# A change to a kernel

A Trainium2 kernel in Tile. Each change is traced through the code before it is run; then its result is given, and at the end why.

## The inputs

From the reference program:

~~~python
D_MODEL = 1024
BATCH = 1
SEQ = 256
DEPTH = 2
N_MEM = 256
HEAD_DIM = 64
N_MEM_HEADS = 4
MEM_WIDTH = N_MEM_HEADS * HEAD_DIM
CONV_WIDTH = D_MODEL - MEM_WIDTH
CONV_K = 3
N_Q_HEADS = CONV_WIDTH // HEAD_DIM
N_KV_HEADS = 4
GROUP = N_Q_HEADS // N_KV_HEADS
Q_WIDTH = N_Q_HEADS * HEAD_DIM
KV_WIDTH = N_KV_HEADS * HEAD_DIM
A_PROJ = 3 * CONV_WIDTH + MEM_WIDTH
B_PROJ = Q_WIDTH + MEM_WIDTH
WINDOW = 128
BLOCK = 128
REL_BUCKETS = 32
REL_MAX_DIST = 128
D_FF = ((8 * D_MODEL + 3 * 256 - 1) // (3 * 256)) * 256
N_A = DEPTH // 2
N_B = DEPTH - N_A
EPS = 1e-5
N_MIXERS = 2
N_ML_LAYERS = (DEPTH + 1) // 2
N_NSA_LAYERS = DEPTH // 2
RMS_EPS = 1e-6
LN_EPS = 1e-6
NEG_INF = -1e30
ML_INNER = 2 * D_MODEL
ML_HEADS = 4
ML_DH = ML_INNER // ML_HEADS
ML_CONV = 4
ML_QKV_BLK = 4
ML_NBLK = ML_INNER // ML_QKV_BLK
ML_CHUNK = 64
NSA_HEADS = 16
NSA_GROUPS = 4
NSA_HPG = NSA_HEADS // NSA_GROUPS
NSA_DK = 64
NSA_DV = 64
NSA_INNER = NSA_HEADS * NSA_DV
ROPE_DIM = NSA_DK // 4
def setup_inputs(seed=0):
    out = dict(first_inputs(seed))
    for name, value in second_inputs(seed + 1).items():
        if name != "x":
            out[name + "_2"] = value
    return out
def setup_inputs(seed=0):
    import zlib
    import numpy as np
    out = dict(_drawn_inputs(seed))
    spreads = {}
    factors = {'kv_norm': 3.934,
     'b_sinks': 6.75,
     'mem_norm': 7.967,
     'ml_conv_b_2': 3.077,
     'ml_ln_w_2': 5.395,
     'ml_skip_2': 8.0,
     'nsa_norm_2': 8.0,
     'nsa_b_gate_2': 8.0,
     'nsa_cmp_pe_2': 4.659,
     'final_norm_2': 2.957}
    for name, (base, spread) in spreads.items():
        noise = np.random.default_rng([zlib.crc32(name.encode()), seed]).standard_normal(out[name].shape)
        drawn = base * np.exp(spread * noise) if base else spread * noise
        out[name] = __import__('jax').numpy.asarray(drawn.astype(out[name].dtype))
    for name, factor in factors.items():
        out[name] = (out[name] * factor).astype(out[name].dtype)
    return out
~~~

## The kernel

This version passes the check below. Parts that the changes do not touch are left out, as marked.

~~~python
from contextlib import ExitStack
import numpy as np
import concourse.bass as bass
import concourse.tile as tile
from concourse import mybir
from concourse.masks import make_identity
from concourse._compat import with_exitstack
F32 = mybir.dt.float32
F32R = mybir.dt.float32r
I32 = mybir.dt.int32
AF = mybir.ActivationFunctionType
OP = mybir.AluOpType
AX = mybir.AxisListType
P = 128
S = 256
D = 1024
NEG = -1.0e30
WARM = 10
RSQ_B = -(0.5 ** (1.0 / 3))
RSQ_A = -((-0.375 * RSQ_B) ** 0.2)
RSQ_GUESS = int(0x5F3759DF + (np.log2(-RSQ_A) - 0.01) * 2 ** 23) - 2 ** 31
def _blocks(name, layer, cols):
    return [(name, layer, np.asarray(cols[i:i + P])) for i in range(0, len(cols), P)]
def _phase_a(blocks):
    out = [("grp", blocks[:4], i) for i in range(4)]
    out += [("blk", b, 0) for b in blocks[4:]]
    return out
def _phase_b(name, layer, nk, rows=None):
    rows = np.arange(nk * P) if rows is None else rows
    out = []
    for h in range(2):
        for i in range(nk // 2):
            out.append(("row", (name, layer, rows[i * 256:(i + 1) * 256],
                                np.arange(512 * h, 512 * h + 512)), i))
    return out
ML_Z_AFTER = ()
OUT_ORDER = [6, 7, 0, 1, 2, 3, 4, 5]
def _phase_k(name, order):
    return [("rowk", (name, 0, k), 0) for k in order]
def _a_in_blocks():
# ... lines 41 to 45 left out
    for i in range(2):
        out.append(q[i]); kinds.append(("q", i))
    out += [c[0], u[0], b[0]]; kinds += [("c", 0), ("u", 0), ("b", 0)]
    for i in range(1, 6):
# ... lines 50 to 52 left out
def _ffn_blocks(layer):
    g = _blocks("w_gate", layer, np.arange(2816))
    u = _blocks("w_up", layer, np.arange(2816))
    out, kinds = [], []
    for i in range(22):
        out += [g[i], u[i]]
        kinds += [("g", i), ("u", i)]
    return out, kinds
def _swa_blocks():
    k = _blocks("w_kv", None, np.arange(256))
    q = _blocks("b_w_q", 0, np.arange(768))
    m = _blocks("b_w_q", 0, np.arange(768, 1024))
    first = m + q[0:2], [("m", 0), ("m", 1), ("q", 0), ("q", 1)]
    return first, (k, [("k", 0), ("k", 1)]), (q[2:], [("q", i) for i in range(2, 6)])
def _ml_blocks():
    x = _blocks("ml_w_in_2", 0, np.arange(2048))
    z = _blocks("ml_w_in_2", 0, np.arange(2048, 4096))
    out, kinds = [], []
    nz = 0
    for i in range(16):
        out.append(x[i]); kinds.append(("x", i))
        if i in ML_Z_AFTER:
            out.append(z[nz]); kinds.append(("z", nz))
            nz += 1
    return out + z[nz:], kinds + [("z", i) for i in range(nz, 16)]
def _nsa_gate_cols():
    h, b = np.meshgrid(np.arange(16), np.arange(3), indexing="xy")
    return (3584 + 3 * h + b).reshape(-1)
def _nsa_blocks():
    def f(a, n):
        return _blocks("nsa_w_in_2", 0, np.arange(a, a + n))
    q, kc, vc = f(0, 1024), f(1024, 256), f(1280, 256)
    ks, kw, z = f(1536, 256), f(2048, 256), f(2560, 1024)
    gate = [("nsa_w_in_2", 0, _nsa_gate_cols())]
    first = kc + vc + ks + kw + gate
    k1 = [(n, i) for n in ("kc", "vc", "ks", "kw") for i in range(2)] + [("g", 0)]
    rest, k2 = [], []
    for i in range(8):
        rest += [q[i], z[i]]
        k2 += [("q", i), ("z", i)]
    return (first, k1), (rest, k2)
def stream():
    out = []
    mk = [("w_mem_kv", l, np.arange(128 * b, 128 * b + 128)) for l in range(2) for b in range(2)]
    out += [("grp", mk, i) for i in range(4)]
    out += [("row2", "w_mem_kv", i) for i in range(4)]
    out += _phase_a(_a_in_blocks()[0])
    out += _phase_b("a_w_out", 0, 8)
    out += _phase_a(_ffn_blocks(0)[0]) + _phase_b("w_down", 0, 22)
    first, kk, rest = _swa_blocks()
    out += _phase_a(first[0])
    out += [("blk", b, 0) for b in kk[0]]
    out += [("row", ("w_kv", None, np.arange(i * 256, i * 256 + 256), np.arange(256, 512)), i)
            for i in range(4)]
    out += [("blk", b, 0) for b in rest[0]]
    out += _phase_k("b_w_out", OUT_ORDER)
    out += _phase_a(_ffn_blocks(1)[0]) + _phase_b("w_down", 1, 22)
    out += _phase_a(_ml_blocks()[0])
    out += _phase_k("ml_w_out_2", range(16))
    first, rest = _nsa_blocks()
    out += _phase_a(first[0])
    vcols = np.concatenate([np.arange(1792, 2048), np.arange(2304, 2560)])
    out += [("row", ("nsa_w_in_2", 0, np.arange(i * 256, i * 256 + 256), vcols), i) for i in range(4)]
    out += [("blk", b, 0) for b in rest[0]]
    out += _phase_k("nsa_w_out_2", range(8))
    return out
# ... lines 119 to 121 left out
    def mat(name, layer):
        a = inputs[name]
        return a if layer is None else a[layer]
# ... lines 125 to 148 left out
_SM = {}
# ... lines 150 to 156 left out
NSM = _n
NGAIN = 72
def lay_small(inputs):
    sm = np.zeros((P, NSM), np.float32)
    def put(name, a):
        o, w = _SM[name]
        a = a.reshape(a.shape[0], -1)
        sm[:a.shape[0], o:o + w] = a
    def feat(v):
        return v.reshape(-1, P).T
# ... lines 167 to 193 left out
def lay_band(rel_bias):
    qi = np.arange(P)[:, None]
    kj = np.arange(2 * P)[None, :]
    dist = qi + P - kj
    ok = (dist >= 0) & (dist < 128)
    dd = np.clip(dist, 1, 127).astype(np.float32)
    large = 16 + (np.log(dd / np.float32(16)) / np.float32(np.log(8.0)) * np.float32(16)).astype(np.int32)
    bucket = np.where(dist < 16, np.clip(dist, 0, 15), np.minimum(large, 31))
    band = np.full((P, 12, 2 * P), NEG, np.float32)
    band.transpose(0, 2, 1)[ok] = rel_bias[bucket[ok]]
    return band
# ... lines 205 to 218 left out
def kernel_body(ctx, tc, ws, xn, memn, small, band, rope, gfin, gfin2,
# ... lines 220 to 225 left out
    def dbg(name, ap):
        if dump is not None and name in dump:
            nc.sync.dma_start(dump[name], ap)
    const = ctx.enter_context(tc.tile_pool(name="const", bufs=1))
    wp = ctx.enter_context(tc.tile_pool(name="wp", bufs=4))
    big = ctx.enter_context(tc.tile_pool(name="big", bufs=1))
    cp = ctx.enter_context(tc.tile_pool(name="cp", bufs=64))
    wk = ctx.enter_context(tc.tile_pool(name="wk", bufs=2))
    sm = ctx.enter_context(tc.tile_pool(name="sm", bufs=8))
    dr = ctx.enter_context(tc.tile_pool(name="dr", bufs=1, space=bass.MemoryType.DRAM))
    ps = ctx.enter_context(tc.tile_pool(name="ps", bufs=1, space=bass.MemoryType.PSUM))
    def bank(tag, name, bufs):
        return ps.tile([P, 512], F32, tag=tag, name=name, bufs=bufs)
    def acc(name="acc"):
        return bank("acc", name, 4)
    def trb(name="trb"):
        return bank("tr", name, 2)
    def att(name="att"):
        return bank("att", name, 2)
    def chunk(name, dt=F32):
        return cp.tile([P, 260], dt, tag="c", name=name)[:, :S]
    def col(name, w=1):
        return sm.tile([P, w], F32, tag="s%d" % w, name=name)
    def load_w(halves=None):
        t = cur[0]
        cur[0] += 1
        raw = wp.tile([P, 1024], F32, tag="raw", name="raw")
        hi = wp.tile([P, 1024], F32R, tag="hi", name="hi")
        lo = wp.tile([P, 1024], F32R, tag="lo", name="lo")
        for s in ([slice(0, 512), slice(512, 1024)] if halves else [slice(0, 1024)]):
            wdma[0] = nc.sync.dma_start(raw[:, s], ws[t][:, s])
            nc.scalar.activation(hi[:, s], raw[:, s], AF.Copy)
            nc.vector.tensor_tensor(lo[:, s], raw[:, s], hi[:, s], op=OP.subtract)
            if halves and s.start == 0:
                halves()
        return specs[t][0], hi, lo
    def load(dst, src):
        with tc.issue_after(wdma[0].ins):
            nc.sync.dma_start(dst, src)
    smt = const.tile([P, NSM], F32, name="smt")
    def sv(name, i=0, n=1, rows=P):
        o = _SM[name][0]
        return smt[:rows, o + i:o + i + n]
    nc.sync.dma_start(smt[:, :NGAIN], small[:, :NGAIN])
    x = [big.tile([P, D], F32, tag="x%d" % tt, name="x%d" % tt) for tt in range(2)]
    mn = [[cp.tile([P, 260], F32, tag="c", name="memn")[:, :S] for _ in range(4)] for tt in range(2)]
    def load_mem(q):
        for tt in range(2):
            nc.sync.dma_start(mn[tt][q], memn[tt * P:(tt + 1) * P, q * S:(q + 1) * S])
    load_mem(0)
    ident = const.tile([P, P], F32, name="ident")
    make_identity(nc, ident)
    def split(src, name, gain=None):
        hi = chunk(name + "h", F32R)
        lo = chunk(name + "l", F32R)
        if gain is None:
            nc.scalar.activation(hi, src, AF.Copy)
            nc.vector.tensor_tensor(lo, src, hi, op=OP.subtract)
        else:
            nc.scalar.activation(hi, src, AF.Copy, scale=gain)
            nc.vector.scalar_tensor_tensor(lo, src, gain, hi, op0=OP.mult, op1=OP.subtract)
        return hi, lo
    def xt_pair():
        hi = big.tile([P, 8, S], F32R, tag="xth", name="xth", bufs=2)
        lo = big.tile([P, 8, S], F32R, tag="xtl", name="xtl", bufs=2)
        return hi, lo
    def split_into(parts):
        for hi, lo, src, gain in parts:
            nc.scalar.activation(hi, src, AF.Copy, scale=gain)
        for hi, lo, src, gain in parts:
            nc.vector.scalar_tensor_tensor(lo, src, gain, hi, op0=OP.mult, op1=OP.subtract)
    def transpose_x(src, tt, half, todo):
        pt = trb("xtp")
        for c in range(4):
            kc = 4 * half + c
            nc.tensor.transpose(pt[:, c * P:(c + 1) * P], src[:, kc * P:(kc + 1) * P], ident)
        s = slice(tt * P, (tt + 1) * P)
        split_into([(pair[0][:, 4 * half + c, s], pair[1][:, 4 * half + c, s], pt[:, c * P:(c + 1) * P],
                     gain[:, 4 * half + c:4 * half + c + 1]) for pair, gain in todo for c in range(4)])
    def sumsq(src, half, ss, scale=1.0):
        junk = cp.tile([P, 512], mybir.dt.bfloat16, tag="c", name="junk")
        nc.scalar.activation(junk, src[:, 512 * half:512 * half + 512], AF.Square, scale=scale,
                             accum_out=ss[:, half:half + 1])
    def rsqrt(v):
        r, t = col("rst"), col("rtm")
        nc.vector.tensor_scalar(r.bitcast(I32), v.bitcast(I32), -0.5, float(RSQ_GUESS),
                                op0=OP.mult, op1=OP.add)
        nc.vector.scalar_tensor_tensor(t, r, v, r, op0=OP.mult, op1=OP.mult)
        nc.vector.scalar_tensor_tensor(t, t, -10.0 / 3 * RSQ_A ** 2, t, op0=OP.add, op1=OP.mult)
        nc.vector.scalar_tensor_tensor(r, t, 5 * RSQ_A ** 4, r, op0=OP.add, op1=OP.mult)
        nc.vector.scalar_tensor_tensor(t, r, v, r, op0=OP.mult, op1=OP.mult)
        nc.vector.scalar_tensor_tensor(r, t, -3 * RSQ_B ** 2, r, op0=OP.add, op1=OP.mult)
        return r
    def mean(ss, eps):
        v = col("var")
        nc.vector.tensor_tensor(v, ss[:, 0:1], ss[:, 1:2], op=OP.add)
        nc.vector.tensor_scalar(v, v, 1.0 / D, eps, op0=OP.mult, op1=OP.add)
        return v
    def bcast_row(cols2, scale8=False):
        pt = trb("rbp")
        for tt in range(2):
            nc.tensor.transpose(pt[:, tt * P:(tt + 1) * P], cols2[tt].to_broadcast([P, P]), ident)
        rb = wk.tile([P, S], F32, tag="rb", name="rb", bufs=2)
        nc.scalar.activation(rb, pt[:, :S], AF.Copy)
        rb8 = None
        if scale8:
            rb8 = wk.tile([P, S], F32, tag="rb8", name="rb8", bufs=2)
            nc.scalar.activation(rb8, pt[:, :S], AF.Copy, scale=0.125)
        return rb, rb8
    def mm3(o, lh, ll, rh, rl, start, stop):
        nc.tensor.matmul(o, lh, rh, start=start, stop=False)
        nc.tensor.matmul(o, lh, rl, start=False, stop=False)
        nc.tensor.matmul(o, ll, rh, start=False, stop=stop)
    jobs = []
    width = [3]
    def tick():
        for g in list(jobs[:width[0]]):
            try:
                next(g)
            except StopIteration:
                jobs.remove(g)
    def drain_to(done):
        while not done():
            tick()
    def proj_a(pair, kinds, evac):
        accs = [acc() for _ in range(4)]
        for i in range(4):
            kind, hi, lo = load_w()
            assert kind == "grp"
            for k2 in range(2):
                kc = 2 * i + k2
                for b in range(4):
                    o = (k2 * 4 + b) * P
                    mm3(accs[b][:, :S], hi[:, o:o + P], lo[:, o:o + P], pair[0][:, kc], pair[1][:, kc],
                        kc == 0, kc == 7)
        for b in range(4):
            evac(kinds[b], accs[b][:, :S])
        proj_blk(pair, kinds[4:6], evac, att)
        proj_blk(pair, kinds[6:], evac)
    def proj_blk(pair, kinds, evac, bank=acc):
        for kd in kinds:
            kind, hi, lo = load_w()
            assert kind == "blk"
            a = bank()
            for kc in range(8):
                mm3(a[:, :S], hi[:, kc * P:kc * P + P], lo[:, kc * P:kc * P + P],
                    pair[0][:, kc], pair[1][:, kc], kc == 0, kc == 7)
            evac(kd, a[:, :S])
            tick()
    def proj_nat(lhs, n, ntile, evac, tail):
        accs = [acc() for _ in range(2)]
        tiles = []
        for i in range(ntile):
            tiles.append(load_w())
        def one(i, tt):
            _, hi, lo = tiles[i]
            for k2 in range(2):
                kc = 2 * i + k2
                lh, ll = lhs(kc)
                o = k2 * 512
                s = slice(tt * P, tt * P + P)
                nc.tensor.matmul(accs[tt][:, :n], lh[:, s], hi[:, o:o + n], start=kc == 0, stop=False)
                nc.tensor.matmul(accs[tt][:, :n], lh[:, s], lo[:, o:o + n], start=False, stop=False)
                nc.tensor.matmul(accs[tt][:, :n], ll[:, s], hi[:, o:o + n], start=False,
                                 stop=kc == 2 * ntile - 1)
# ... lines 391 to 394 left out
        for tt in range(2):
# ... lines 396 to 398 left out
    def residual(lhs, ntile, after, r=None):
        for h in range(2):
            def ev(tt, p, h=h):
                xs = x[tt][:, 512 * h:512 * h + 512]
                if r is None:
                    nc.vector.tensor_tensor(xs, p, xs, op=OP.add)
                else:
                    nc.vector.scalar_tensor_tensor(xs, p, r[tt], xs, op0=OP.mult, op1=OP.add)
                after(tt, h)
            proj_nat(lhs, 512, ntile, ev, min(2, ntile))
    def residual_k(lhs, order, after, tail=2):
        accs = [[acc() for _ in range(2)] for _ in range(2)]
        late = []
        n = len(order)
        for m, kc in enumerate(order):
            drain_to(lambda: lhs[kc] is not None)
            kind, hi, lo = load_w()
            assert kind == "rowk"
            def one(tt, h, m=m, kc=kc, hi=hi, lo=lo):
                s = slice(tt * P, tt * P + P)
                c = slice(512 * h, 512 * h + 512)
                o = accs[tt][h]
                nc.tensor.matmul(o, lhs[kc][0][:, s], hi[:, c], start=m == 0, stop=False)
                nc.tensor.matmul(o, lhs[kc][0][:, s], lo[:, c], start=False, stop=False)
                nc.tensor.matmul(o, lhs[kc][1][:, s], hi[:, c], start=False, stop=m == n - 1)
            if m < n - tail:
                for tt in range(2):
                    for h in range(2):
                        one(tt, h)
                tick()
            else:
                late.append(one)
        for tt in range(2):
            for h in range(2):
                for one in late:
                    one(tt, h)
                xs = x[tt][:, 512 * h:512 * h + 512]
                nc.vector.tensor_tensor(xs, accs[tt][h], xs, op=OP.add)
                after(tt, h)
    class Norm:
        def __init__(self, gain, eps, scale8=False, gain2=None, final=False):
            self.eps, self.scale8, self.final = eps, scale8, final
            self.pair = xt_pair()
            self.todo = [(self.pair, gain)]
            if gain2 is not None:
                self.pair2 = xt_pair()
                self.todo.append((self.pair2, gain2))
            self.ss = [col("ss", 2) for _ in range(2)]
            self.ss2 = [col("ss", 2) for _ in range(2)]
            self.r = [None, None]
            self.v = [None, None]
# ... lines 450 to 470 left out
        def scale_x(self):
            for tt in range(2):
                nc.vector.tensor_scalar(x[tt], x[tt], rsqrt(self.v[tt]), None, op0=OP.mult)
    mpair = xt_pair()
    mss = [col("ss", 4) for _ in range(2)]
    def mem_transpose(q):
        pt = trb("mtp")
        for kc in range(2):
            for tt in range(2):
                o = kc * S + tt * P
                nc.tensor.transpose(pt[:, o:o + P], mn[tt][q][:, kc * P:(kc + 1) * P], ident)
        return pt
    def mem_split(q, pt):
        split_into([(mpair[0][:, 2 * q + kc], mpair[1][:, 2 * q + kc], pt[:, kc * S:(kc + 1) * S],
                     sv("mem_norm", 2 * q + kc)) for kc in range(2)])
    def mem_stats():
        out = []
        for tt in range(2):
            for q in range(4):
                junk = cp.tile([P, 512], mybir.dt.bfloat16, tag="c", name="junk")
                nc.scalar.activation(junk[:, :S], mn[tt][q], AF.Square, accum_out=mss[tt][:, q:q + 1])
            v = col("var")
            nc.vector.tensor_reduce(v, mss[tt], axis=AX.X, op=OP.add)
            nc.vector.tensor_scalar(v, v, 1.0 / D, 1e-5, op0=OP.mult, op1=OP.add)
            out.append(rsqrt(v))
        return out
    MK = [[None, None], [None, None]]
    def ev_mk(kd, p):
        l, b = kd
        t = [chunk("mk") for _ in range(2)]
        for hh in range(2):
            s = slice(64 * hh, 64 * hh + 64)
            o = slice(64 - 64 * hh, 128 - 64 * hh)
            nc.gpsimd.memset(t[hh][o], 0.0)
            nc.vector.tensor_tensor(t[hh][s], p[s], mrb[s], op=OP.mult)
        MK[l][b] = t
    accs = [acc() for _ in range(4)]
    def mem_keys(i, hi, lo):
        for k2 in range(2):
            kc = 2 * i + k2
            for b in range(4):
                o = (k2 * 4 + b) * P
                mm3(accs[b][:, :S], hi[:, o:o + P], lo[:, o:o + P], mpair[0][:, kc], mpair[1][:, kc],
                    kc == 0, kc == 7)
# ... lines 515 to 532 left out
        for tt in range(2):
            nc.sync.dma_start(x[tt], xn[tt * P:(tt + 1) * P])
        mr = mem_stats()
    mrb, _ = bcast_row(mr)
    for b in range(4):
        ev_mk((b // 2, b % 2), accs[b][:, :S])
    MV = {}
    def ev_mv(tt, p):
        for l in range(2):
            MV[tt, l] = chunk("mv")
            nc.scalar.activation(MV[tt, l], p[:, l * S:(l + 1) * S], AF.Copy, scale=mr[tt])
    proj_nat(lambda kc: (mpair[0][:, kc], mpair[1][:, kc]), 512, 4, ev_mv, 0)
    nm0 = Norm(sv("mix0", 0, 8), 1e-5, scale8=True)
    for h in range(2):
        for tt in range(2):
            nm0(tt, h)
    def softmax_tail(pr, sums, extra=None):
        rs = col("rs", 2)
        nc.vector.reciprocal(rs, sums)
        for hh in range(2):
            nc.vector.tensor_scalar(pr[hh], pr[hh], rs[:, hh:hh + 1], None, op0=OP.mult)
    def spread(pr, tt, nkb, pts):
        pt = trb("ptp")
        for kb in range(nkb):
            for hh in range(2):
                o = (kb * 2 + hh) * P
                nc.tensor.transpose(pt[:, o:o + P], pr[hh][:, kb * P:(kb + 1) * P], ident)
        for kb in range(nkb):
            src = pt[:, kb * 256:kb * 256 + 256].rearrange("p (h q) -> p h q", h=2)
            dst = pts[kb]
            if dst.shape[2] == S:
                dst = dst[:, :, tt * P:(tt + 1) * P]
            nc.scalar.activation(dst, src, AF.Copy)
    def wide():
        return wk.tile([P, 2, S], F32, tag="mpt", name="pts", bufs=6)
    def narrow():
        return chunk("ptn").rearrange("p (h q) -> p h q", h=2)
    def mem_attention(qT, l, b, yT):
        prs = []
        for tt in range(2):
            pl = att("mlg")
            mx, sums = col("mx", 2), col("sums", 2)
            pr = [chunk("pr") for _ in range(2)]
            prs.append(pr)
            for hh in range(2):
                nc.tensor.matmul(pl[:, hh * S:(hh + 1) * S], qT[:, tt * P:(tt + 1) * P], MK[l][b][hh],
                                 start=True, stop=True)
            lg = pl.rearrange("p (h k) -> p h k", h=2)
            nc.vector.tensor_reduce(mx, lg, axis=AX.X, op=OP.max, negate=True)
            for hh in range(2):
                nc.scalar.activation(pr[hh], lg[:, hh], AF.Exp, bias=mx[:, hh:hh + 1],
                                     accum_out=sums[:, hh:hh + 1])
            softmax_tail(pr, sums)
            yield
        pts = [wide(), wide()]
        for tt in range(2):
            spread(prs[tt], tt, 2, pts)
            yield
        po = att("mpv")
        for kb in range(2):
            for hh in range(2):
                v = MV[kb, l][:, (2 * b + hh) * 64:(2 * b + hh) * 64 + 64]
                nc.tensor.matmul(po[64 * hh:64 * hh + 64, :S], v, pts[kb][:, hh], start=kb == 0, stop=kb == 1)
        yT[6 + b] = split(po[:, :S], "ym")
    yT = [None] * 8
    tmp = {}
    def ev_a(kd, p):
        k, i = kd
        if k == "q":
            q = chunk("qm")
            nc.vector.tensor_tensor(q, p, nm0.rb8, op=OP.mult)
            jobs.append(mem_attention(q, 0, i, yT))
        elif k == "c":
            c = chunk("cc")
            nc.vector.tensor_tensor(c, p, nm0.rb, op=OP.mult)
            nc.gpsimd.tensor_tensor(c, c, nm0.rb, op=OP.mult)
            tmp["c"] = c
# ... lines 610 to 627 left out
        def ev(kd, p):
            k, i = kd
            t = chunk("ff")
            if k == "g":
                nc.vector.tensor_tensor(t, p, nm.rb, op=OP.mult)
                nc.scalar.activation(t, t, AF.Silu)
                tmp["s"] = t
            else:
                nc.vector.tensor_tensor(t, p, tmp["s"], op=OP.mult)
                gT.append(split(t, "gt"))
# ... lines 638 to 646 left out
    KE = [None] * 4
    KO = [None] * 4
    VN = [None, None]
# ... lines 650 to 670 left out
    nsink = const.tile([P, 12], F32, name="nsink")
    nc.gpsimd.tensor_scalar(nsink, sv("sinks", 0, 12), -1.0, None, op0=OP.mult)
    def swa(i):
        g2 = [(2 * i + hh) // 3 for hh in range(2)]
        prs = []
        for tt in range(2):
# ... lines 677 to 680 left out
            full = [cp.tile([P, 260], F32, tag="c", name="pr") for _ in range(2)]
# ... lines 682 to 695 left out
        pts = [wide(), narrow()]
        for tt in range(2):
# ... lines 698 to 701 left out
        for hh in range(2):
            v = VN[0][:, g2[hh] * 64:g2[hh] * 64 + 64]
            nc.tensor.matmul(po[64 * hh:64 * hh + 64, :S], v, pts[0][:, hh], start=True, stop=False)
        for hh in range(2):
# ... lines 706 to 713 left out
    gft = big.tile([P, D], F32, tag="gf", name="gft", bufs=1)
    load(gft, gfin.to_broadcast([P, D]))
    first, kk, rest = _swa_blocks()
    proj_a(nm1.pair, first[1], ev_b)
    proj_blk(nm1.pair2, kk[1], ev_b)
    def ev_v(tt, p):
        VN[tt] = chunk("vn")
        nc.scalar.activation(VN[tt], p, AF.Copy, scale=nm1.r[tt])
# ... lines 722 to 728 left out
    gml = const.tile([P, 8], F32, name="gml")
    nc.vector.tensor_tensor(gml, sv("fin", 0, 8), sv("mln", 0, 8), op=OP.mult)
    nml = Norm(gml, 1e-5, final=True)
    def w4(name):
        return sv(name, 0, 64).rearrange("p (t i j) -> p t i j", t=4, i=4)
    wif = sv("wif", 0, 384).rearrange("p (s t i g) -> p s t i g", s=3, t=4, i=4)
    AM = const.tile([P, 4, 4, 4], F32, name="am")
    t4 = const.tile([P, 4, 4, 4], F32, name="t4")
# ... lines 737 to 742 left out
    RA = const.tile([P, 16, 4], F32, name="ra")
    dA = dr.tile([4, P, 16], F32, name="da")
    load(dA.rearrange("t n c -> n t c"), AM.rearrange("p t a b -> p t (a b)"))
    load(RA, dA.rearrange("t (k m) (j c) -> (m j) (t k) c", k=4, j=4))
    WF = []
    t8 = const.tile([P, 4, 4, 8], F32, name="t8")
    for s, names in ((0, (("wq", 0), ("wk", 1))), (1, (("wv", 2),))):
        f = const.tile([P, 4, 4, 8], F32, name="f%d" % s)
# ... lines 751 to 759 left out
        d = dr.tile([4, P, 32], F32, name="df%d" % s)
        load(d.rearrange("t n c -> n t c"), f.rearrange("p t j g -> p t (j g)"))
        w = const.tile([P, 16, 32], F32, name="wf%d" % s)
# ... lines 763 to 765 left out
    bmask = const.tile([P, 32], F32, name="bmask")
# ... lines 767 to 771 left out
    def blockdiag(r, c):
        b = chunk("bd")[:, :P]
        nc.gpsimd.tensor_tensor(b.rearrange("p (m j) -> p m j", j=4),
                                bmask.unsqueeze(2).to_broadcast([P, 32, 4]),
                                r[:, c:c + 1, :].to_broadcast([P, 32, 4]), op=OP.mult)
        return b
    sel = const.tile([P, 32], F32, name="sel")
    nc.vector.tensor_reduce(sel, ident.rearrange("p (c r) -> p r c", c=4), axis=AX.X, op=OP.add)
    ones4 = const.tile([4, S], F32, name="ones4")
    nc.gpsimd.memset(ones4, 1.0)
    mskT = const.tile([P, S], F32, name="mskT")
# ... lines 783 to 785 left out
    mskN = const.tile([P, S], F32, name="mskN")
# ... lines 787 to 797 left out
    def ml_head(t):
# ... lines 799 to 806 left out
        for tt in range(2):
# ... lines 808 to 811 left out
            for h in range(2):
                v = cp.tile([P, 260], F32, tag="c", name="vnat")
# ... lines 814 to 828 left out
    def silu2(z):
        th = chunk("th")
        nc.scalar.activation(th, z, AF.Tanh, scale=0.5)
        nc.vector.scalar_tensor_tensor(z, th, 1.0, z, op0=OP.add, op1=OP.mult)
        return z
# ... lines 834 to 861 left out
    RC = const.tile([P, 2, P], F32, name="rc")
    def ml_gates():
# ... lines 864 to 866 left out
        pr = att("gsum")
# ... lines 868 to 885 left out
        nc.scalar.activation(rt[64:68], xf, AF.Exp, scale=-1.0)
        yield
        yield
        pt = trb("rtp")
        for tt in range(2):
            nc.tensor.transpose(pt[:, tt * P:(tt + 1) * P], rt[:, tt * P:(tt + 1) * P], ident)
        nc.scalar.activation(RC, pt[:, :S].rearrange("p (t c) -> p t c", t=2), AF.Copy)
        tmp["gates"] = True
    yml = [None] * 16
    def ml_score(t):
        while "gates" not in tmp:
            yield
        pm = trb("mb")
        for tt in range(2):
            nc.tensor.transpose(pm[:, tt * P:(tt + 1) * P],
# ... lines 901 to 906 left out
        nc.scalar.activation(w1[:, :P], w1[:, :P], AF.Exp, bias=RC[:, 1, t:t + 1])
        yield
        pq = att("qk")
        for c in range(4):
# ... lines 911 to 919 left out
        for tt in range(2):
# ... lines 921 to 926 left out
            st = sm.tile([P, 2, 6], F32, tag="bst", name="bst")
            mv = col("mv", 2)
            full = [cp.tile([P, 260], F32, tag="c", name="hn") for _ in range(2)]
            hn[tt] = [f[:, :256] for f in full]
            rd, den = col("rd"), full[0][:, 256:257]
            for h, n in enumerate((257, 256)):
                nc.scalar.activation(full[h][:, :n], pn[h][:, :n], AF.Copy)
                nc.vector.bn_stats(st[:, h], hn[tt][h])
            nc.vector.bn_aggr(mv, st)
            nc.vector.tensor_scalar(rd, den, -1.0, RC[:, tt, 64 + t:65 + t], op0=OP.mult, op1=OP.max)
            nc.vector.tensor_tensor(rd, den, rd, op=OP.max)
            nc.vector.reciprocal(rd, rd)
            v = col("lv")
            nc.vector.tensor_scalar(v, mv[:, 1:2], rd, rd, op0=OP.mult, op1=OP.mult)
            nc.vector.tensor_scalar(v, v, 1e-6, None, op0=OP.add)
            nc.vector.tensor_tensor(rd, rd, rsqrt(v), op=OP.mult)
            for h in range(2):
                nc.vector.tensor_scalar(hn[tt][h], hn[tt][h], mv[:, 0:1], rd, op0=OP.subtract, op1=OP.mult)
            yield
        for c in range(4 * t, 4 * t + 4):
            nc.scalar.activation(xc[c], xc[c], AF.Copy, scale=sv("mskip", c))
        while sz[4 * t + 3] is None:
            yield
        for hp in range(2):
            pt = trb("htp")
            for ii in range(2):
# ... lines 953 to 962 left out
            for ii, c in enumerate(cs):
                yml[c] = split(ys[ii], "yl")
            yield
    width[0] = 2
    proj_a(nml.pair, _ml_blocks()[1], ev_ml)
    nmn = Norm(sv("nsan", 0, 8), 1e-6, scale8=True)
    residual_k(yml, range(16), nmn)
    dbg("x_ml", x[0])
    w1t = []
    for kv in range(2):
        w1t.append([])
        for m2 in range(8):
            a = chunk("cw1")
            load(a, cw1[:, kv, m2 * 256:m2 * 256 + 256])
            w1t[kv].append(a)
    w2t = const.tile([P, 2, 64], F32, name="w2t")
    load(w2t, cw2)
    rp = const.tile([P, 2, S], F32, name="rp")
    load(rp, rope)
    cmask = const.tile([P, 2, 16], F32, name="cmask")
    nc.gpsimd.memset(cmask, 0.0)
    nc.gpsimd.affine_select(out=cmask, in_=cmask, compare_op=OP.is_ge, fill=NEG, base=-31,
                            pattern=[[P, 2], [-16, 16]], channel_multiplier=1)
    valid = const.tile([P, 1], F32, name="valid")
# ... lines 987 to 989 left out
    KCM = const.tile([P, 4, 2, 16], F32, name="kcm")
    nc.gpsimd.memset(KCM, 0.0)
    VCM = [chunk("vcm") for g in range(4)]
    for g in range(4):
        nc.gpsimd.memset(VCM[g], 0.0)
    KEO = {}
    for br in ("ks", "kw"):
        for g in range(4):
            KEO[br, g] = [chunk("keo"), chunk("keo")]
            nc.gpsimd.memset(KEO[br, g][0][64:128], 0.0)
            nc.gpsimd.memset(KEO[br, g][1][0:64], 0.0)
    kcv = big.tile([P, 8, S], F32, tag="xth", name="kcv", bufs=2)
    KC = {"kc": kcv[:, 0:4], "vc": kcv[:, 4:8]}
    gate = const.tile([P, 2, 48], F32, name="gate")
    VS = {}
    shuf = list(range(32))
    for i in range(8):
        shuf[i], shuf[i + 8] = i + 8, i
    pcm = [const.tile([P, 2, 4, 32], F32, name="pcm%d" % i) for i in range(2)]
    for i in range(2):
        nc.gpsimd.memset(pcm[i], 0.0)
    qn = [None] * 8
    qr = [None] * 8
    szn = [None] * 8
    yn = [None] * 8
    ptc = [None] * 4
    def rope_to(q, outs):
        sh = chunk("sh")
        nc.vector.stream_shuffle(sh, q, shuf)
        nc.gpsimd.tensor_tensor(sh, sh, rp[:, 1], op=OP.mult)
        a = chunk("rcs")
        nc.vector.tensor_tensor(a, q, rp[:, 0], op=OP.mult)
        for o, s in outs:
            nc.vector.tensor_tensor(o, a[s], sh[s], op=OP.add)
    def compress():
        hid = {}
        for kv, name in enumerate(("kc", "vc")):
            ph = att("hid")
            for m4 in range(4):
                X = chunk("X")
                Xv = X.rearrange("p (m g c) -> p m g c", m=4, g=4)
                nc.gpsimd.memset(Xv[:, :, :, 15:16], 0.0)
                for mm in range(4):
                    m = 4 * m4 + mm
                    src = KC[name][:, :, 2 * m:2 * m + 225:16]
                    nc.vector.tensor_scalar(Xv[:, mm, :, 0:15], src, sv("pe", kv * 16 + m), None, op0=OP.add)
                    nc.tensor.matmul(ph[0:64, 0:P], X[:, mm * 64:mm * 64 + 64],
                                     w1t[kv][m // 2][:, (m % 2) * P:(m % 2) * P + P],
                                     start=m == 0, stop=m == 15)
            h = wk.tile([64, P], F32, tag="hid", name="hid", bufs=2)
            th = chunk("th")[0:64, 0:P]
            nc.scalar.activation(th, ph[0:64, 0:P], AF.Tanh, scale=0.5)
            nc.vector.scalar_tensor_tensor(h, th, 1.0, ph[0:64, 0:P], op0=OP.add, op1=OP.mult)
            hid[name] = h
            yield
        for name in ("kc", "vc"):
            pt = trb("hidT")
            nc.tensor.transpose(pt[:, 0:64], hid[name], ident[0:64, 0:64])
            ht = wk.tile([P, 64], F32, tag="hidT", name="hidT", bufs=2)
            nc.scalar.activation(ht, pt[:, 0:64], AF.Copy, scale=0.5)
            hid[name] = ht
        yield
        pk = att("kcmp")
        nc.tensor.matmul(pk[0:64, 0:64], w2t[:, 0], hid["kc"], start=True, stop=True)
        kv4 = pk[0:64, 0:64].rearrange("p (g c) -> p g c", g=4)
        nc.scalar.activation(KCM[0:64, :, 0], kv4, AF.Copy)
        nc.scalar.activation(KCM[64:128, :, 1], kv4, AF.Copy)
        pv = att("vcmp")
        for g in range(4):
            for hh in range(4):
                nc.tensor.matmul(pv[32 * hh:32 * hh + 16, g * 64:g * 64 + 64],
                                 hid["vc"][:, g * 16:g * 16 + 16], w2t[:, 1], start=True, stop=True,
                                 tile_position=(0, 32 * hh))
        for g in range(4):
            for hh in range(4):
                nc.scalar.activation(VCM[g][32 * hh:32 * hh + 16, hh * 64:hh * 64 + 64],
                                     pv[32 * hh:32 * hh + 16, g * 64:g * 64 + 64], AF.Copy)
        tmp["cmp"] = True
    def cmp_group(g):
        while "cmp" not in tmp:
            yield
        pl = att("clg")
        for tt in range(2):
            for pp in range(2):
                o = tt * 64 + pp * 32
                nc.tensor.matmul(pl[:, o:o + 32], qn[2 * g + pp][:, tt * P:(tt + 1) * P],
                                 KCM[:, g].rearrange("p h c -> p (h c)"), start=True, stop=True)
        sc = wk.tile([P, 2, 4, 16], F32, tag="csc", name="csc", bufs=2)
        nc.vector.tensor_tensor(sc, pl[:, 0:P].rearrange("p (t h c) -> p t h c", t=2, h=4),
                                cmask.unsqueeze(2).to_broadcast([P, 2, 4, 16]), op=OP.add)
        mx = sm.tile([P, 2, 4], F32, tag="cmx", name="cmx")
        nc.vector.tensor_reduce(mx, sc, axis=AX.X, op=OP.max)
        nc.vector.tensor_tensor(sc, sc, mx.unsqueeze(3).to_broadcast([P, 2, 4, 16]), op=OP.subtract)
        nc.scalar.activation(sc, sc, AF.Exp)
        su = sm.tile([P, 2, 4], F32, tag="csu", name="csu")
        nc.vector.tensor_reduce(su, sc, axis=AX.X, op=OP.add)
        nc.vector.reciprocal(su, su)
        nc.vector.tensor_tensor(su, su, gate[:, :, 4 * g:4 * g + 4], op=OP.mult)
        pc = pcm[g % 2]
        nc.vector.tensor_tensor(pc[:, :, :, 0:16], sc, su.unsqueeze(3).to_broadcast([P, 2, 4, 16]),
                                op=OP.mult)
        yield
        yield
        pt = trb("ctp")
        for tt in range(2):
            nc.tensor.transpose(pt[:, tt * P:(tt + 1) * P], pc[:, tt].rearrange("p h c -> p (h c)"), ident)
        ptc[g] = chunk("ptc")
        nc.scalar.activation(ptc[g], pt[:, :S], AF.Copy)
    def nsa_pair(i):
        g = i // 2
        prs = {}
        for tt in range(2):
            n = P * (1 + tt)
            for b, br in enumerate(("ks", "kw")):
                pl = att("nlg")
                lg = pl.rearrange("p (h k) -> p h k", h=2)[:, :, :n]
                mx, sums = col("mx", 2), col("sums", 2)
                pr = [chunk("pr")[:, :n] for _ in range(2)]
                prs[b, tt] = pr
                for hh in range(2):
                    nc.tensor.matmul(lg[:, hh], qr[i][:, tt * P:(tt + 1) * P], KEO[br, g][hh][:, :n],
                                     start=True, stop=True)
                for hh in range(2):
                    nc.vector.tensor_tensor_reduce(pr[hh], lg[:, hh], mskN[:, S - n:], -1.0, -NEG,
                                                   OP.add, OP.min, mx[:, hh:hh + 1])
                    nc.scalar.activation(pr[hh], pr[hh], AF.Exp, scale=-1.0, bias=mx[:, hh:hh + 1],
                                         accum_out=sums[:, hh:hh + 1])
                rs = col("rs", 2)
                nc.vector.reciprocal(rs, sums)
                h0 = 16 * (1 + b) + 2 * i
                nc.vector.tensor_tensor(rs, rs, gate[:, tt, h0:h0 + 2], op=OP.mult)
                for hh in range(2):
                    nc.vector.tensor_scalar(pr[hh], pr[hh], rs[:, hh:hh + 1], None, op0=OP.mult)
            yield
        pts = [[wide(), narrow()] for _ in range(2)]
        for tt in range(2):
            for b in range(2):
                spread(prs[b, tt], tt, 1 + tt, pts[b])
            yield
        while ptc[g] is None:
            yield
        po = att("npv")
        nc.tensor.matmul(po[:, :S], VCM[g][:, (i % 2) * P:(i % 2) * P + P], ptc[g], start=True, stop=False)
        for b in range(2):
            for kb in range(2):
                for hh in range(2):
                    v = VS[kb, b][:, g * 64:g * 64 + 64]
                    nc.tensor.matmul(po[64 * hh:64 * hh + 64, kb * P:S], v, pts[b][kb][:, hh],
                                     start=False, stop=(b == 1 and kb == 1))
        y = chunk("yn")
        nc.vector.scalar_tensor_tensor(y, po[:, :S], 0.5, szn[i], op0=OP.mult, op1=OP.mult)
        yn[i] = split(y, "yn")
    def ev_n(kd, p):
        k, i = kd
        rb = nmn.rb
        if k in ("kc", "vc"):
            for g in (2 * i, 2 * i + 1):
                s = slice(64 * (g % 2), 64 * (g % 2) + 64)
                nc.vector.tensor_tensor(KC[k][0:64, g], p[s], rb[s], op=OP.mult)
                nc.vector.tensor_tensor(KC[k][64:128, g, 0:S - 1], p[s, 1:S], rb[s, 1:S], op=OP.mult)
            if k == "vc" and i == 1:
                jobs.append(compress())
        elif k in ("ks", "kw"):
            a = chunk("kra")
            nc.vector.tensor_tensor(a, p, rb, op=OP.mult)
            outs = []
            for g in (2 * i, 2 * i + 1):
                s = slice(64 * (g % 2), 64 * (g % 2) + 64)
                outs += [(KEO[k, g][0][0:64], s), (KEO[k, g][1][64:128], s)]
            rope_to(a, outs)
        elif k == "g":
            gt = chunk("gt")
            nc.vector.tensor_tensor(gt[0:48], p[0:48], rb[0:48], op=OP.mult)
            nc.vector.tensor_scalar(gt[0:48], gt[0:48], sv("bgate", rows=48), None, op0=OP.add)
            nc.scalar.activation(gt[0:48], gt[0:48], AF.Tanh, scale=0.5)
            nc.vector.tensor_scalar(gt[0:48], gt[0:48], 0.5, 0.5, op0=OP.mult, op1=OP.add)
            pt = trb("gtp")
            for tt in range(2):
                nc.tensor.transpose(pt[:, tt * 48:tt * 48 + 48], gt[0:48, tt * P:(tt + 1) * P],
                                    ident[0:48, 0:48])
            nc.scalar.activation(gate, pt[:, 0:96].rearrange("p (t c) -> p t c", t=2), AF.Copy)
            nc.vector.tensor_scalar(gate[:, 0, 0:16], gate[:, 0, 0:16], valid, None, op0=OP.mult)
        elif k == "q":
            qn[i] = chunk("qn")
            nc.vector.tensor_tensor(qn[i], p, nmn.rb8, op=OP.mult)
            qr[i] = chunk("qr")
            rope_to(qn[i], [(qr[i], slice(0, P))])
        else:
            szn[i] = chunk("szn")
            nc.vector.tensor_tensor(szn[i], p, rb, op=OP.mult)
            silu2(szn[i])
            if i % 2:
                jobs.append(cmp_group(i // 2))
                jobs.append(nsa_pair(i - 1))
                jobs.append(nsa_pair(i))
    width[0] = 2
    first, rest = _nsa_blocks()
    proj_a(nmn.pair, first[1], ev_n)
    def ev_vs(tt, p):
        for b in range(2):
            VS[tt, b] = chunk("vs")
            nc.scalar.activation(VS[tt, b], p[:, b * S:(b + 1) * S], AF.Copy, scale=nmn.r[tt])
    proj_nat(lambda kc: (nmn.pair[0][:, kc], nmn.pair[1][:, kc]), 512, 4, ev_vs, 0)
    proj_blk(nmn.pair, rest[1], ev_n)
    gf2 = big.tile([P, D], F32, tag="gf", name="gf2", bufs=1)
    load(gf2, gfin2.to_broadcast([P, D]))
    fss = [col("ss", 2) for _ in range(2)]
    def last(tt, h):
        sumsq(x[tt], h, fss[tt])
        if h == 1:
            r = rsqrt(mean(fss[tt], 1e-6))
            for hh in range(2):
                c = slice(512 * hh, 512 * hh + 512)
                xs = x[tt][:, c]
                nc.gpsimd.tensor_tensor(xs, xs, gf2[:, c], op=OP.mult)
# ... lines 1205 to 1226 left out
def kernel(**inputs):
# ... lines 1228 to 1232 left out
    for name, a in lay_inputs(inputs).items():
        arrays["in_%s_dram" % name] = a
        args.append(nc.dram_tensor("in_%s_dram" % name, a.shape, mybir.dt.from_np(a.dtype),
                                   kind="ExternalInput").ap())
    out = nc.dram_tensor("out_0_dram", (S, D), F32, kind="ExternalOutput").ap()
# ... lines 1238 to 1242 left out
~~~

## The check

Each version is built for the chip and then run in the instruction-level simulator with its race detector on. The run must end, and the outputs must be finite and agree with the reference within bounds. A version can fail by a data race, a semaphore race, a deadlock, NaN or inf, wrong values, a read of memory that it has not written, or a refusal by the build. The simulator fills memory that was never written with NaN and refuses most reads of bytes that still belong to an earlier tile. Tile gives a tile its slot at its first write; tiles of one tag take their slots in the order in which the code first writes them, while other ready work may be reordered; a deadlock over slots is found when the kernel is built.

## Change 1, to the kernel above

~~~diff
--- before.py
+++ after.py
@@ -34,6 +34,7 @@
                                 np.arange(512 * h, 512 * h + 512)), i))
     return out
 ML_Z_AFTER = ()
+NSA_AHEAD = 2
 OUT_ORDER = [6, 7, 0, 1, 2, 3, 4, 5]
 def _phase_k(name, order):
     return [("rowk", (name, 0, k), 0) for k in order]
@@ -86,10 +87,13 @@
     gate = [("nsa_w_in_2", 0, _nsa_gate_cols())]
     first = kc + vc + ks + kw + gate
     k1 = [(n, i) for n in ("kc", "vc", "ks", "kw") for i in range(2)] + [("g", 0)]
-    rest, k2 = [], []
+    rest, k2 = q[:NSA_AHEAD], [("q", i) for i in range(NSA_AHEAD)]
     for i in range(8):
-        rest += [q[i], z[i]]
-        k2 += [("q", i), ("z", i)]
+        rest.append(z[i])
+        k2.append(("z", i))
+        if i + NSA_AHEAD < 8:
+            rest.append(q[i + NSA_AHEAD])
+            k2.append(("q", i + NSA_AHEAD))
     return (first, k1), (rest, k2)
 def stream():
     out = []
@@ -245,7 +249,7 @@
     def chunk(name, dt=F32):
         return cp.tile([P, 260], dt, tag="c", name=name)[:, :S]
     def col(name, w=1):
-        return sm.tile([P, w], F32, tag="s%d" % w, name=name)
+        return sm.tile([P, w], F32, tag="s%d" % w, name=name, bufs=32)
     def load_w(halves=None):
         t = cur[0]
         cur[0] += 1
@@ -339,11 +343,15 @@
     jobs = []
     width = [3]
     def tick():
-        for g in list(jobs[:width[0]]):
+        n = 0
+        for g in list(jobs):
             try:
-                next(g)
+                n += next(g) != "wait"
             except StopIteration:
                 jobs.remove(g)
+                n += 1
+            if n == width[0]:
+                break
     def drain_to(done):
         while not done():
             tick()
@@ -546,9 +554,11 @@
     for h in range(2):
         for tt in range(2):
             nm0(tt, h)
-    def softmax_tail(pr, sums, extra=None):
+    def softmax_tail(pr, sums, factor=None):
         rs = col("rs", 2)
         nc.vector.reciprocal(rs, sums)
+        if factor is not None:
+            nc.vector.tensor_tensor(rs, rs, factor, op=OP.mult)
         for hh in range(2):
             nc.vector.tensor_scalar(pr[hh], pr[hh], rs[:, hh:hh + 1], None, op0=OP.mult)
     def spread(pr, tt, nkb, pts):
@@ -573,7 +583,7 @@
             pl = att("mlg")
             mx, sums = col("mx", 2), col("sums", 2)
             pr = [chunk("pr") for _ in range(2)]
-            prs.append(pr)
+            prs.append((pr, sums))
             for hh in range(2):
                 nc.tensor.matmul(pl[:, hh * S:(hh + 1) * S], qT[:, tt * P:(tt + 1) * P], MK[l][b][hh],
                                  start=True, stop=True)
@@ -582,11 +592,11 @@
             for hh in range(2):
                 nc.scalar.activation(pr[hh], lg[:, hh], AF.Exp, bias=mx[:, hh:hh + 1],
                                      accum_out=sums[:, hh:hh + 1])
-            softmax_tail(pr, sums)
             yield
         pts = [wide(), wide()]
         for tt in range(2):
-            spread(prs[tt], tt, 2, pts)
+            softmax_tail(*prs[tt])
+            spread(prs[tt][0], tt, 2, pts)
             yield
         po = att("mpv")
         for kb in range(2):
@@ -894,7 +904,7 @@
     yml = [None] * 16
     def ml_score(t):
         while "gates" not in tmp:
-            yield
+            yield "wait"
         pm = trb("mb")
         for tt in range(2):
             nc.tensor.transpose(pm[:, tt * P:(tt + 1) * P],
@@ -946,7 +956,7 @@
         for c in range(4 * t, 4 * t + 4):
             nc.scalar.activation(xc[c], xc[c], AF.Copy, scale=sv("mskip", c))
         while sz[4 * t + 3] is None:
-            yield
+            yield "wait"
         for hp in range(2):
             pt = trb("htp")
             for ii in range(2):
@@ -968,13 +978,12 @@
     nmn = Norm(sv("nsan", 0, 8), 1e-6, scale8=True)
     residual_k(yml, range(16), nmn)
     dbg("x_ml", x[0])
-    w1t = []
-    for kv in range(2):
-        w1t.append([])
-        for m2 in range(8):
+    w1t = [[], []]
+    def load_cw1(n):
+        for m2 in range(4 * (n % 2), 4 * (n % 2) + 4):
             a = chunk("cw1")
-            load(a, cw1[:, kv, m2 * 256:m2 * 256 + 256])
-            w1t[kv].append(a)
+            load(a, cw1[:, n // 2, m2 * 256:m2 * 256 + 256])
+            w1t[n // 2].append(a)
     w2t = const.tile([P, 2, 64], F32, name="w2t")
     load(w2t, cw2)
     rp = const.tile([P, 2, S], F32, name="rp")
@@ -1013,14 +1022,13 @@
     szn = [None] * 8
     yn = [None] * 8
     ptc = [None] * 4
-    def rope_to(q, outs):
+    def rope_to(q, out):
         sh = chunk("sh")
         nc.vector.stream_shuffle(sh, q, shuf)
         nc.gpsimd.tensor_tensor(sh, sh, rp[:, 1], op=OP.mult)
         a = chunk("rcs")
         nc.vector.tensor_tensor(a, q, rp[:, 0], op=OP.mult)
-        for o, s in outs:
-            nc.vector.tensor_tensor(o, a[s], sh[s], op=OP.add)
+        nc.vector.tensor_tensor(out, a, sh, op=OP.add)
     def compress():
         hid = {}
         for kv, name in enumerate(("kc", "vc")):
@@ -1067,7 +1075,7 @@
         tmp["cmp"] = True
     def cmp_group(g):
         while "cmp" not in tmp:
-            yield
+            yield "wait"
         pl = att("clg")
         for tt in range(2):
             for pp in range(2):
@@ -1105,29 +1113,27 @@
                 lg = pl.rearrange("p (h k) -> p h k", h=2)[:, :, :n]
                 mx, sums = col("mx", 2), col("sums", 2)
                 pr = [chunk("pr")[:, :n] for _ in range(2)]
-                prs[b, tt] = pr
+                prs[b, tt] = pr, sums
                 for hh in range(2):
                     nc.tensor.matmul(lg[:, hh], qr[i][:, tt * P:(tt + 1) * P], KEO[br, g][hh][:, :n],
                                      start=True, stop=True)
                 for hh in range(2):
                     nc.vector.tensor_tensor_reduce(pr[hh], lg[:, hh], mskN[:, S - n:], -1.0, -NEG,
                                                    OP.add, OP.min, mx[:, hh:hh + 1])
+                for hh in range(2):
                     nc.scalar.activation(pr[hh], pr[hh], AF.Exp, scale=-1.0, bias=mx[:, hh:hh + 1],
                                          accum_out=sums[:, hh:hh + 1])
-                rs = col("rs", 2)
-                nc.vector.reciprocal(rs, sums)
-                h0 = 16 * (1 + b) + 2 * i
-                nc.vector.tensor_tensor(rs, rs, gate[:, tt, h0:h0 + 2], op=OP.mult)
-                for hh in range(2):
-                    nc.vector.tensor_scalar(pr[hh], pr[hh], rs[:, hh:hh + 1], None, op0=OP.mult)
             yield
         pts = [[wide(), narrow()] for _ in range(2)]
         for tt in range(2):
             for b in range(2):
-                spread(prs[b, tt], tt, 1 + tt, pts[b])
+                h0 = 16 * (1 + b) + 2 * i
+                softmax_tail(*prs[b, tt], gate[:, tt, h0:h0 + 2])
+            for b in range(2):
+                spread(prs[b, tt][0], tt, 1 + tt, pts[b])
             yield
         while ptc[g] is None:
-            yield
+            yield "wait"
         po = att("npv")
         nc.tensor.matmul(po[:, :S], VCM[g][:, (i % 2) * P:(i % 2) * P + P], ptc[g], start=True, stop=False)
         for b in range(2):
@@ -1136,6 +1142,8 @@
                     v = VS[kb, b][:, g * 64:g * 64 + 64]
                     nc.tensor.matmul(po[64 * hh:64 * hh + 64, kb * P:S], v, pts[b][kb][:, hh],
                                      start=False, stop=(b == 1 and kb == 1))
+        while szn[i] is None:
+            yield "wait"
         y = chunk("yn")
         nc.vector.scalar_tensor_tensor(y, po[:, :S], 0.5, szn[i], op0=OP.mult, op1=OP.mult)
         yn[i] = split(y, "yn")
@@ -1146,17 +1154,17 @@
             for g in (2 * i, 2 * i + 1):
                 s = slice(64 * (g % 2), 64 * (g % 2) + 64)
                 nc.vector.tensor_tensor(KC[k][0:64, g], p[s], rb[s], op=OP.mult)
-                nc.vector.tensor_tensor(KC[k][64:128, g, 0:S - 1], p[s, 1:S], rb[s, 1:S], op=OP.mult)
-            if k == "vc" and i == 1:
-                jobs.append(compress())
+                nc.scalar.activation(KC[k][64:128, g, 0:S - 1], KC[k][0:64, g, 1:S], AF.Copy)
         elif k in ("ks", "kw"):
             a = chunk("kra")
             nc.vector.tensor_tensor(a, p, rb, op=OP.mult)
-            outs = []
+            kr = chunk("kr")
+            rope_to(a, kr)
             for g in (2 * i, 2 * i + 1):
                 s = slice(64 * (g % 2), 64 * (g % 2) + 64)
-                outs += [(KEO[k, g][0][0:64], s), (KEO[k, g][1][64:128], s)]
-            rope_to(a, outs)
+                nc.scalar.activation(KEO[k, g][0][0:64], kr[s], AF.Copy)
+                nc.scalar.activation(KEO[k, g][1][64:128], kr[s], AF.Copy)
+            load_cw1(2 * ("ks", "kw").index(k) + i)
         elif k == "g":
             gt = chunk("gt")
             nc.vector.tensor_tensor(gt[0:48], p[0:48], rb[0:48], op=OP.mult)
@@ -1169,20 +1177,21 @@
                                     ident[0:48, 0:48])
             nc.scalar.activation(gate, pt[:, 0:96].rearrange("p (t c) -> p t c", t=2), AF.Copy)
             nc.vector.tensor_scalar(gate[:, 0, 0:16], gate[:, 0, 0:16], valid, None, op0=OP.mult)
+            jobs.append(compress())
         elif k == "q":
             qn[i] = chunk("qn")
             nc.vector.tensor_tensor(qn[i], p, nmn.rb8, op=OP.mult)
             qr[i] = chunk("qr")
-            rope_to(qn[i], [(qr[i], slice(0, P))])
+            rope_to(qn[i], qr[i])
+            if i % 2:
+                jobs.append(cmp_group(i // 2))
+                jobs.append(nsa_pair(i - 1))
+                jobs.append(nsa_pair(i))
         else:
             szn[i] = chunk("szn")
             nc.vector.tensor_tensor(szn[i], p, rb, op=OP.mult)
             silu2(szn[i])
-            if i % 2:
-                jobs.append(cmp_group(i // 2))
-                jobs.append(nsa_pair(i - 1))
-                jobs.append(nsa_pair(i))
-    width[0] = 2
+    width[0] = 3
     first, rest = _nsa_blocks()
     proj_a(nmn.pair, first[1], ev_n)
     def ev_vs(tt, p):
~~~

### Trace

1. The hunks in order.
 - `NSA_AHEAD = 2` and `_nsa_blocks`: weight order q/z, shared by `stream()` and `proj_blk`.
 - `col`: tags `s1`, `s2`, `s4` go from 8 to 32 slots.
 - `tick`: a job yielding `"wait"` no longer uses up width.
 - `softmax_tail`: `factor`; `rs` has tag `s2`, shape [P,2].
 - `mem_attention`: normalisation moves next to `spread`.
 - `ml_score`: two waits are marked.
 - `load_cw1`: 16 chunks (tag `c`) are loaded later, four per call.
 - `rope_to`: one full-height output.
 - `cmp_group`, `nsa_pair`: marked waits; `sums` kept over yields; `exp` after both reduces; a new wait on `szn[i]` while `po` (PSUM tag `att`, 2 banks) is held.
 - `ev_n`: upper half of `KC` copied by ScalarE from the lower half; `KEO` filled by ScalarE from `kr`; `compress` queued at `g`; pair jobs queued at odd q; width 3.

2. Block order. `rest` starts as `q[:2]`, a fresh list. Trip i=0 appends z0, q2; i=3 appends z3, q5; i=5 appends z5, q7; i=6 and 7 append only z6 and z7. The result has 16 blocks: q0 q1 z0 q2 z1 q3 z2 q4 z3 q5 z4 q6 z5 q7 z6 z7. `k2` is built in the same trips. `stream()` uses `rest[0]` and the kernel `rest[1]` of the same function, so weights and kinds agree.

3. `w1t`. Are all 16 tiles filled before `compress` reads them? ks0 gives n=0: m2 0..3 into `w1t[0]`; ks1 gives n=1: 4..7 into `w1t[0]`; kw0 and kw1 give n=2, 3 into `w1t[1]`. `k1` puts `g` last, and `compress` is queued only there. `w1t[kv][m // 2]` indexes 0..7 in the appended order. Filled, under that name, before the first read.

4. `KC`. The old upper half was `p[s,1:S]*rb[s,1:S]`; the new one reads `KC[k][0:64, g, 1:S]`, written by the line above with the same product. Source and destination do not overlap (partitions 0..63 against 64..127), both are SBUF and fp32, and dim 0 steps one partition. Column 255 of the upper half stays unwritten; `2 * m:2 * m + 225:16` ends at 30+224=254 for m=15. No NaN is read. Moving partitions 0..63 to 64..127 on ScalarE is also the form of `KCM[64:128, :, 1]` from `pk[0:64]`.

5. `KEO`. `rope_to(a, kr)` writes all 128 partitions of `kr`. For g odd, `kr[64:128]` goes to `KEO[..][0][0:64]` and `KEO[..][1][64:128]`; the other halves keep their memset zeros. The old adds took `a[s]` and `sh[s]` with the same `s`, so values match. The VectorE add now has two inputs both starting at partition 0, so the different-quadrant hang in the Trainium skill's VectorE page has no case here.

6. Normalisation. `prs[b, tt] = pr, sums` unpacks into `softmax_tail(pr, sums, factor)`. `gate[:, tt, h0:h0+2]` is [P,2], like `rs`; for i=7, b=1, h0=46 and the end is 48, the width of `gate`. The multiplications are the old ones, before the `spread` that reads `pr`. In `mem_attention` the factor is absent, so only the reciprocal scaling runs, also before `spread`. The calls in `swa` are left out; the old third parameter was unused in the function, and no printed line passes it.

7. Now the job schedule: can `po` be held while waiting, filling the two `att` banks? A cycle is conceivable: a later `pr` chunk needs a bank, and `szn` must take its `c` slot after that `pr`. Ticks by hand, names C, M (cmp), P (pair), counting one tick per `proj_blk` item:
 - g: C hidden kc. q0: C hidden vc.
 - q1: C hidT, M0 waits uncounted, P0 tt0, P1 tt0.
 - z0: C ends, M0 first yield, P0 tt1.
 - q2: M0 second yield, P0 spread0, P1 tt1.
 - z1: M0 ends (`ptc[0]`), P0 spread1, P1 spread0.
 - q3: P0 reaches `po`; `szn[0]` was set at z0; ends. P1 spread1; M1 first yield.
 - z2: P1 ends with `szn[1]` set; M1; P2 tt0.
 - q4: M1 ends, P2 tt1, P3 tt0. z3: P2 spread0, P3 tt1.
 - q5: P2 spread1, P3 spread0, M2. z4: P2 ends, P3 spread1, M2.
 - q6: P3 ends, M2 ends, P4 tt0. z5: P4 tt1, P5 tt0.
 - q7: P4 spread0, P5 tt1, M3. z6: P4 spread1, P5 spread0, M3.
 - z7: P4 ends, P5 spread1, M3 ends. P5 to P7 finish under `residual_k`'s drain, all `szn` set.
 The new wait never yields with `po` held.

8. Could hidden ticks in `proj_nat` (lines partly left out) change that? Suppose C is finished before q0. Then q1: M0, P0, P1 advance; z0 and q2 take them through tt1 and spread0; z1 through spread1; q3 ends both, with z0 and z1 already evacuated. The conclusion holds.

9. Wide tiles: tag `mpt`, 6 slots, two per pair from spread0 until `po`. In step 7 at most two pairs are between those points: 4 slots. `mem_attention` still takes its two after normalising, under width 3: 6, as its allocation points did not move.

10. `s2` slots. Each `tt` step of a pair takes four (`mx`, `sums` twice); with three jobs at most 12 per tick. `sums` of tt0 is consumed two ticks later, after about 24 allocations, below 32; truly live `sums` are at most 4 per pair. Increased depth covers the longer life. Bytes: 24 more small slots for each of three tags, a few hundred bytes to roughly 2 KiB with padding; the full SBUF total cannot be formed from the printed lines.

11. Tag `c`, 64 slots. Fixed: VCM 4, KEO 16, VS 4 = 24; w1t 16 makes 40 until C's second tick, and X, `kra`, `kr`, `sh`, `rcs` are transient. At q1: 24 + 4 (qn, qr) + 8 `pr` = 36. At q4: 24 + yn 4 + `pr` 12 + a few q and szn, about 50. At z7: 24 + yn 10 + P5's `pr`, narrow tiles, q and szn, below 64.

12. ML waits. With marked waits, a later `ml_score` could run if an earlier one had to wait for `sz`. At that wait no PSUM tile appears held: `full` has been copied from `pn` and the `htp` tile comes afterwards. Each waiting score holds 4 `hn` chunks. Its score inputs have no printed use beyond that point. `ev_ml` and `ml_head` are partly left out, so the exact chunk count there stays open; no printed line shows it exceeding 64. A drain cannot spin: all `sz` are evacuated in `proj_a` before `residual_k`.

13. Early q jobs: P0 needs `qr[0]`, `KEO`, `gate`, all written before q1; `VS` is written by the `proj_nat` before `rest`; `szn[i]` is guarded. M reads `qn[2g+pp]` with pp 0, 1, both set at odd i. The `pcm[g % 2]` reuse by M2 follows M0's transpose in code, so Tile orders it.

14. Weighing: no fault follows from the printed lines. The riskiest new access is the final read of `szn[i]` with `po` held; the z-before-`po` schedule of step 7 and `while szn[i] is None` close it. Residual doubt lies in slot pressure in the partly hidden ML section and in the small SBUF growth. The forecast is a pass.

Verdict before the run: it passes the check (chance of passing: 80 in 100).

### Result

The version passed the check.

## Why change 1 passed

A near version deadlocked:

~~~text
DeadlockException: Deadlock detected!
Tile sums_10850 (needed by I-10857, InstActivation from kernel.py::1118) is waiting for a slot of tag 's2' of pool 'sm' (bufs=8); all of that tag's slots are held by mx_10849, sums_10733, sums_10744, sums_10755, sums_10766, sums_10817, sums_10828, sums_10839.
Tile hi_11347 (needed by I-11350, InstActivation from kernel.py::257) is waiting for a slot of tag 'hi' (without tag= or offset=, a tile's tag is its name) of pool 'wp' (bufs=4); all of that tag's slots are held by hi_11104, hi_11160, hi_11200, hi_11245.
[cut]
~~~

From that version to this one (the hunks that bear on the fault; 13 others are left out):

~~~diff
--- before.py
+++ after.py
@@ -246,5 +250,5 @@
         return cp.tile([P, 260], dt, tag="c", name=name)[:, :S]
     def col(name, w=1):
-        return sm.tile([P, w], F32, tag="s%d" % w, name=name)
+        return sm.tile([P, w], F32, tag="s%d" % w, name=name, bufs=32)
     def load_w(halves=None):
         t = cur[0]
~~~

The place most likely to break is tag `s2`. `nsa_pair` now keeps `sums` across yields: they are released only when `nc.vector.reciprocal(rs, sums)` in `softmax_tail` reads them. That `rs` also takes an `s2` slot, after the later `mx` and `sums`.

The near version had `col` without `bufs=32`, so 8 slots. The message lists seven `sums` and `mx_10849` as holders while `sums_10850` waits for its first write by the `exp` activation. The spacing likely means two pairs, each with two `tt` and two branches: eight `sums`, plus the current `mx`, is nine. The reciprocal that would free one comes later in the tag's order, so nothing can move. The rule is from the message (all slots of the tag held) and the stated order of first writes. The waiting `hi_11347` is likely a consequence.

`return sm.tile([P, w], F32, tag="s%d" % w, name=name, bufs=32)` leaves room: at most four `sums` per pair, so twelve for three pairs, plus `mx` and `rs`. In the kernel before the change, `rs` was taken and `sums` consumed in the same pair step with no yield between, which kept eight slots enough. Whether eight would suffice with the rest of the passing version is not run.

On a chip. No chip run of this version is shown, and a pass in the simulator leaves that open.

The trace in hindsight. The forecast was right. Step 10 decided it: "truly live `sums` are at most 4 per pair" against 32 slots. It did not work out the cycle through `rs`, and step 14 ranked `szn[i]` above `s2`.

Step 10 does not match step 7 in one place: "consumed two ticks later". By step 7's own schedule P1 has tt0 at q1 and spread0 at z1, three ticks later. Recounting step 7 tick by tick gives the same schedule.

Step 12 rested on left-out lines of `ml_score`, `ev_ml` and `ml_head`, and step 8 on the hidden part of `proj_nat`. The result settles, for the build and the simulator, the open doubts about tag `c` slots in the ML section and about the SBUF growth.

To carry over. When a change keeps a small tile alive across a generator's yields, count the tag's live tiles over all interleaved jobs, and check whether the instruction that frees them must itself take a slot of that same tag later in the code's order.
